# A change to a kernel

A Trainium2 kernel in raw Bass. Each change is traced through the code before it is run; then its result is given, and at the end why.

## The inputs

From the reference program:

~~~python
D_MODEL = 1024
BATCH = 1
SEQ = 512
DEPTH = 2
HEAD_DIM = 64
N_HEADS_DIL = 6
N_HEADS_DSA = 4
N_HEADS_MLA = 6
MIX_WIDTH = (N_HEADS_DIL + N_HEADS_DSA + N_HEADS_MLA) * HEAD_DIM
DILATIONS = ((128, 1), (512, 4), (2048, 16))
IDX_HEADS = 8
IDX_DIM = 64
DSA_TOPK = 256
Q_BLOCK = 128
MLA_Q_RANK = 256
MLA_KV_RANK = 128
MLA_NOPE = 64
MLA_ROPE = 32
MLA_V = 64
ROPE_THETA = 10000.0
N_BUCKETS = 32
MAX_DISTANCE = 2048
N_BIAS_HEADS = N_HEADS_DIL + N_HEADS_DSA
N_EXPERTS = 64
TOP_K = 8
EXPERT_FF = 256
SHARED_FF = 256
ROUTED_SCALE = 2.5
MOE_BLOCK = 128
DN_ALPHA = (2 * DEPTH) ** 0.25
DN_BETA = (8 * DEPTH) ** -0.25
LN_EPS = 1e-5
RMS_EPS = 1e-6
IN_SIZES = (
    N_HEADS_DIL * HEAD_DIM, N_HEADS_DIL * HEAD_DIM, N_HEADS_DIL * HEAD_DIM,
    N_HEADS_DSA * HEAD_DIM, N_HEADS_DSA * HEAD_DIM, N_HEADS_DSA * HEAD_DIM,
    IDX_HEADS * IDX_DIM, IDX_DIM, IDX_HEADS,
    MLA_Q_RANK, MLA_KV_RANK, MLA_ROPE,
)
VALUE_SEGMENTS = (2, 5)
IN_WIDTH = sum(IN_SIZES)
~~~

The reference program's inputs, by name, type and shape:

~~~text
x: float32 [1, 512, 1024]
positions: int32 [1, 512]
w_in: float32 [2, 1024, 2920]
mla_q_norm: float32 [2, 256]
mla_w_uq: float32 [2, 256, 576]
mla_kv_norm: float32 [2, 128]
mla_w_ukv: float32 [2, 128, 768]
w_out: float32 [2, 1024, 1024]
ln1_g: float32 [2, 1024]
ln1_b: float32 [2, 1024]
router_w: float32 [2, 1024, 64]
router_bias: float32 [2, 64]
exp_w1: float32 [2, 64, 1024, 256]
exp_w3: float32 [2, 64, 1024, 256]
exp_w2: float32 [2, 64, 256, 1024]
sh_w1: float32 [2, 1024, 256]
sh_w3: float32 [2, 1024, 256]
sh_w2: float32 [2, 256, 1024]
ln2_g: float32 [2, 1024]
ln2_b: float32 [2, 1024]
rel_bias: float32 [32, 10]
~~~

## The kernel

This version passes the check below. Parts that the changes do not touch are left out, as marked.

~~~python
import math
from contextlib import ExitStack
import numpy as np
import concourse.bass as bass
import concourse.mybir as mybir
from concourse.alu_op_type import AluOpType as ALU
F32 = mybir.dt.float32
I32 = mybir.dt.int32
F32R = mybir.dt.float32r
BF16 = mybir.dt.bfloat16
ACT = mybir.ActivationFunctionType
AX = mybir.AxisListType
P = 128
D, SEQ, DEPTH = 1024, 512, 2
NT = SEQ // P
KD = D // P
HD = 64
H_DIL, H_DSA, H_MLA = 6, 4, 6
# ... lines 19 to 21 left out
RQ, RKV, NOPE, ROPE = 256, 128, 64, 32
MQ = NOPE + ROPE
N_BUCKETS, MAX_DISTANCE = 32, 2048
NE, TOPK, FF, SFF = 64, 8, 256, 256
ROUTED_SCALE = 2.5
ALPHA = (2 * DEPTH) ** 0.25
# ... lines 28 to 30 left out
NEG = -1e30
TAKEN = -3e38
CAP = 100
MAX_PASSES = -(-SEQ // CAP)
NOT_ROUTED = 4096.0
ABSENT = 8192.0
PLACES = SEQ * TOPK
IDX, IDX_LOW, DEST, DEST_LOW, GATES = 0, 1, 2, 3, 4
PART = 8
# ... lines 40 to 54 left out
PEN_COLUMNS = 9 * P
SPAN = P + SEQ - 1
# ... lines 57 to 61 left out
def _constants():
# ... lines 63 to 73 left out
    absent = np.zeros((P, PART))
    absent[0, [IDX, DEST]] = ABSENT
# ... lines 76 to 78 left out
    mask = np.where(p[:, None] + (SEQ - P) - np.arange(SEQ)[None] >= 0, 0.0, NEG)
# ... lines 80 to 88 left out
def _named(ctx, nc, names):
    return {n: ctx.enter_context(nc.semaphore(n)) for n in names.split()}
def _two_views(nc, ctx, name, shape):
    at = -(-nc.sbuf_base // 32) * 32
    loaded = ctx.enter_context(nc.sbuf_tensor(name, shape, F32))
    return loaded, nc.alloc_sbuf_tensor_at(name + "_lo", shape, F32R, offset=at)
def _restart(nc, sems):
    numbers = [s.num for s in sems.values()]
# ... lines 97 to 100 left out
def _setup(nc, d, sb):
    with ExitStack() as ctx:
        S = _named(ctx, nc, "consts_in x_in table_in positions_in bias_psum bias_row bias_row_out flip0_in flip1_in flip2_in flip3_in flip4_in mask_in bias_turned bias_out bias_stored "
                            "angle quarter sines numbers tokens")
# ... lines 105 to 116 left out
        ps = ctx.enter_context(nc.psum_tensor("ps_bias", [P, 2, 512], F32))
        ps_f = [ctx.enter_context(nc.psum_tensor(f"ps_flip{i}", [P, 512], F32)) for i in range(4)]
        half = (SPAN + 1) // 2
        x_in = d["x"].rearrange("o (t p) m -> p (o t) m", p=P)
        with nc.Block() as block:
            @block.sync
            def _(sp):
# ... lines 124 to 147 left out
            def _(pe):
# ... lines 149 to 161 left out
            def _(dve):
# ... lines 163 to 169 left out
                dve.tensor_copy(sb["number"][:], once[:, P:P + CAP]).then_inc(S["numbers"], 1)
                dve.tensor_copy(sb["ones"][:], once[:, P + CAP:]).then_inc(S["numbers"], 1)
                dve.wait_ge(S["positions_in"], 32)
                parts = sb["parts"]
# ... lines 174 to 206 left out
            def _(act):
# ... lines 208 to 228 left out
def _projections(nc, d, sb, l):
# ... lines 230 to 237 left out
    with ExitStack() as ctx:
        S = _named(ctx, nc, "w_in w_hi w_lo xT_lo small_in unit_made unit_out rel_used "
                            "squares mean_squares root latent_ready dve_step q_roped k_roped pool_step kr_zero")
# ... lines 241 to 261 left out
        ps = [ctx.enter_context(nc.psum_tensor(f"pp{i}", [P, 512], F32)) for i in range(BANKS1)]
        x_sb = sb["x"]
        junk = score
        ident = sb["square"][:, 0:P]
# ... lines 266 to 270 left out
        with nc.Block() as block:
            @block.sync
            def _(sp):
# ... lines 274 to 288 left out
            def _(pe):
                waited = set()
                for u, x in enumerate(units):
# ... lines 292 to 306 left out
                    elif kind in ("rest", "dv", "sv"):
                        t = x[-1]
                        n = CHUNKS[c][1]
                        rows = slice(t * P, (t + 1) * P)
# ... lines 311 to 315 left out
                    elif kind in ("ik", "iq", "dqk", "sqk"):
                        m = x[1] % 2 if kind != "ik" else 0
                        cols = slice(m * P, (m + 1) * P)
# ... lines 319 to 369 left out
            def _(act):
# ... lines 371 to 440 left out
            def _(dve):
                steps = 0
                def step(i):
                    nonlocal steps
                    i.then_inc(S["dve_step"], 1)
                    steps += 1
                    dve.wait_ge(S["dve_step"], steps)
# ... lines 448 to 487 left out
                    step(dve.tensor_tensor(diag, diag, sb["mask"][:, SEQ - P:SEQ], ALU.add))
# ... lines 489 to 496 left out
                    dve.tensor_scalar(sb["pen"][:, PEN_AT[i]:PEN_AT[i] + w], sc, TAKEN / 2, NEG, ALU.is_gt, ALU.mult)
# ... lines 498 to 500 left out
            def _(pool):
                steps = 0
                def step(i):
                    nonlocal steps
                    i.then_inc(S["pool_step"], 1)
                    steps += 1
                    pool.wait_ge(S["pool_step"], steps)
                half = ROPE // 2
# ... lines 509 to 524 left out
def _attention(nc, d, sb, l):
# ... lines 526 to 531 left out
    with ExitStack() as ctx:
        S = _named(ctx, nc, "scores_made logits_out probs_out turned probsT_out heads_made head_out "
                            "pen_added recips w_out_in bias_in")
# ... lines 535 to 539 left out
        total = ctx.enter_context(nc.sbuf_tensor("total", [P, NU], F32))
# ... lines 541 to 545 left out
        ident = sb["square"][:, 0:P]
        o_sb = sb["o"]
        at = PEN_AT
        def q_of(kind, h, i):
            cols = slice(i * P, (i + 1) * P)
# ... lines 551 to 572 left out
        with nc.Block() as block:
            @block.sync
            def _(sp):
# ... lines 576 to 580 left out
            def _(pe):
# ... lines 582 to 614 left out
            def _(dve):
# ... lines 616 to 641 left out
            def _(act):
# ... lines 643 to 648 left out
                for u, (kind, h, i) in enumerate(units):
# ... lines 650 to 653 left out
                    act.activation(probs[:, u % NP, 0:w], neg[:, u % NS, 0:w], ACT.Exp, bias=negmax[:, u:u + 1],
                                   scale=-1.0, accum_out=total[:, u:u + 1]).then_inc(S["probs_out"], 1)
# ... lines 656 to 659 left out
            def _(pool):
# ... lines 661 to 667 left out
NORM_SEMS = "row_sum mean variance variance_eps deviation inverse centred"
# ... lines 669 to 681 left out
def _norm_variance(dve, S, st, t):
    dve.wait_ge(S["variance"], t + 1)
    dve.tensor_scalar(st[:, 3, t:t + 1], st[:, 2, t:t + 1], 1.0 / D, LN_EPS, ALU.mult, ALU.add).then_inc(S["variance_eps"], 1)
def _norm_scale(dve, S, st, shift, out, t, done):
# ... lines 686 to 689 left out
    dve.scalar_tensor_tensor(out=out, in0=out, scalar=st[:, 4, t:t + 1], in1=shift[:], op0=ALU.mult, op1=ALU.add
                             ).then_inc(done, 1)
# ... lines 692 to 699 stand in the diff
        junk = T("junk3", [P, D], BF16)
        st = T("st3", [P, 5, NT])
        gain, shift = T("gain1", [P, D]), T("shift1", [P, D])
        x1T = T("x1T", [P, KD, SEQ])
# ... lines 704 to 711 stand in the diff
        gsum = T("gsum", [P, 2, NT])
        cnt = T("cnt", [P, MAX_PASSES])
        ps = lambda name, shape: ctx.enter_context(nc.psum_tensor(name, shape, F32))
        ps_a, ps_mix, ps_x = ps("ps_a", [P, KD, P]), ps("ps_mix", [P, D]), ps("ps_x", [P, KD, P])
        ps_r, ps_c = ps("ps_r", [P, 2, NT, NE]), ps("ps_c", [P, 512])
        flat_a, flat_x = (q[:].rearrange("p k c -> p (k c)") for q in (ps_a, ps_x))
        early = SEQ - P
        square = sb["square"]
# ... lines 720 to 726 stand in the diff
                row = lambda name, n: d[name][bass.ds(l, 1)].to_broadcast([P, n])
                sp.dma_start(gain[:], row("ln1_g", D)).then_inc(S["norm_in"], 16)
                sp.dma_start(shift[:], row("ln1_b", D)).then_inc(S["norm_in"], 16)
                sp.dma_start(rb[:], row("router_bias", NE)).then_inc(S["small_in"], 16)
# ... lines 731 to 737 stand in the diff
                    sp.dma_start(d["x1_rows"][t * P:(t + 1) * P, :], x_sb[:, t, :]).then_inc(S["x1_out"], 16)
                sp.wait_ge(S["x1_out"], 64)
                sp.wait_ge(S["ahead_in"], AHEAD)
            @block.gpsimd
# ... lines 742 to 747 stand in the diff
                    if t:
                        pe.wait_ge(S["oT_out"], t)
# ... lines 750 to 752 left out
                def mix(t):
                    pe.wait_ge(S["oT_out"], t + 1)
                    if t:
                        pe.wait_ge(S["row_sum"], t)
# ... lines 757 to 775 left out
                def shared_up(q, first, last):
                    for k in range(KD):
                        mm = pe.matmul(up_bank[q][:, first:last], w13[:, q // 2, k, (q % 2) * P:(q % 2 + 1) * P],
                                       x1T[:, k, first:last], start=(k == 0), stop=(k == KD - 1))
                    return mm
                turn_o(0)
                turn_o(1)
                for t in range(NT):
# ... lines 784 to 786 left out
                    if t >= 1:
# ... lines 788 to 794 stand in the diff
                shared_up(0, 0, early)
                turn_x(NT - 1)
                pe.wait_ge(S["row_sum"], NT)
# ... lines 798 to 806 stand in the diff
                        pe.matmul(ps_r[:, 1, t, :], ones, mask[:, q, :], start=(q == 0), stop=False)
                    mm = pe.matmul(ps_r[:, 1, t, :], earlier, mask[:, t, :], start=(t == 0), stop=True)
# ... lines 809 to 823 stand in the diff
                    act.wait_ge(S["oT_made"], t + 1)
                    if t >= 2:
                        act.wait_ge(S["mixed"], t - 1)
                    act.copy(oT[:, t % 2].rearrange("p k c -> p (k c)"), flat_a).then_inc(S["oT_out"], 1)
                def copy_x(t):
                    act.wait_ge(S["x1T_made"], t + 1)
# ... lines 830 to 847 left out
            def _(dve):
                steps = 0
                def step(i):
                    nonlocal steps
                    i.then_inc(S["route_step"], 1)
                    steps += 1
                    dve.wait_ge(S["route_step"], steps)
# ... lines 855 to 874 left out
                dve.tensor_scalar(mask[:], left[:], NEG / 10, None, ALU.is_lt).then_inc(S["mask_ready"], 1)
# ... lines 876 to 881 left out
                parts = sb["parts"]
# ... lines 883 to 889 left out
                for t in range(NT):
                    o = dve.tensor_scalar(place[:, t, :], place[:, t, :], sb["row"][:, PLACE_AT + t:PLACE_AT + t + 1], None, ALU.add)
# ... lines 892 to 917 stand in the diff
class Turn:
    def __init__(self, lap, step):
        self.lap, self.step = lap, step
# ... lines 921 to 929 stand in the diff
        return self.lap * (LAP // slots) + self.step // slots + 1
# ... lines 931 to 942 left out
def _load_ahead(sp, d, sb, l, landed):
    up, down = _expert_weights(d)
    sp.dma_start(sb["w2_first"][:], down[bass.ds(l * NE, 1)].rearrange("o p j c -> p (o j) c")).then_inc(landed, 16)
    for e in range(EARLY_UP):
# ... lines 947 to 959 stand in the diff
        w13, w13_lo = ([first[:, i] for i in range(EARLY_UP)] + [other[:, i] for i in range(SLOTS - EARLY_UP)]
                       for first, other in ((sb["w13"], w13_other), (sb["w13_lo"], w13_other_lo)))
        w2, w2_lo = ([first[:]] + [other[:, i] for i in range(SLOTS - 1)]
# ... lines 963 to 976 stand in the diff
        ps_h, ps_p = ps("ps_h", [P, 4, P]), ps("ps_p", [P, 512])
        ident = sb["square"][:, 0:P]
        ident_cap = sb["square"][0:CAP, 0:CAP]
        number, ones = sb["number"][:], sb["ones"]
        posm = sb["posm"]
        HALF = KD // 2
        with nc.Block() as block:
# ... lines 984 to 990 stand in the diff
                        sp.wait_ge(S["up_made"], x.n - SLOTS + 1)
                    if x.has(-EARLY_UP):
                        sp.dma_start(w13[x.slot][:, 0], w1[e].rearrange("o p k f -> p (o k) f")).then_inc(S[f"up{x.slot}_in"], 16)
                        sp.dma_start(w13[x.slot][:, 1], w3[e].rearrange("o p k f -> p (o k) f")).then_inc(S[f"up{x.slot}_in"], 16)
                    if x.has(-SLOTS):
                        sp.wait_ge(S["down_made"], x.n - SLOTS + 1)
                    if x.has(-1):
                        sp.dma_start(w2[x.slot], w2d[e].rearrange("o p j c -> p (o j) c")).then_inc(S[f"dn{x.slot}_in"], 16)
                _laps(sp, load)
                sp.wait_ge(S["rows_turned"], NE)
                sp.wait_ge(S["up_made"], NE - SLOTS + EARLY_UP)
                sp.wait_ge(S["down_made"], NE - SLOTS + 1)
                _load_ahead(sp, d, sb, l, S["ahead_in"])
                sp.wait_ge(S["ahead_in"], AHEAD)
# ... lines 1005 to 1012 stand in the diff
                                            bass.IndirectOffsetOnAxis(ap=index[0:CAP, x.step, 0:1], axis=0),
                                            bounds_check=SEQ - 1, oob_is_err=False).then_inc(S[f"rows{x.slot}_in"], 16)
                def put(x):
# ... lines 1016 to 1050 stand in the diff
                        mm = pe.transpose(ps_t[:, k, 0:CAP], rows[0:CAP, x.slot, k::KD], ident_cap)
                    mm.then_inc(S["rows_turned"], 1)
# ... lines 1053 to 1076 left out
                def down(x):
                    b = x.slot % 2
                    pe.wait_ge(S["dn_lo"], x.n + 1)
                    pe.wait_ge(S["hidden_lo"], x.n + 1)
                    if x.has(-1):
                        pe.wait_ge(S["y_made"], x.n)
                    for c in range(2):
                        for j in range(2):
                            y_out, cols = ps_y[0:CAP, c * 512:(c + 1) * 512], slice(c * 512, (c + 1) * 512)
                            hi, lo = hiddenT_hi[:, b, j, :], hiddenT_lo[:, b, j, :]
                            w_hi, w_lo = w2_hi[:, b, j, cols], w2_lo[x.slot][:, j, cols]
                            pe.matmul(y_out, hi, w_hi, start=(j == 0), stop=False)
# ... lines 1089 to 1100 stand in the diff
                    up(x, 1)
                    if x.has(1):
                        turn_rows(x + 1)
                    if x.has(-1):
                        down(x + -1)
                _laps(pe, step)
                turn_hidden(LAST)
                down(LAST)
            @block.vector
# ... lines 1110 to 1128 stand in the diff
                    if x.has(-2):
                        dve.wait_ge(S["hidden_turned"], x.n - 1)
                    dve.tensor_tensor(hidden[0:CAP, b, :], ps_up[b][0:CAP, 1, :], silu[0:CAP, b, :], ALU.mult
                                      ).then_inc(S["hidden_ready"], 1)
                def up_lo(x, half):
                    k = slice(HALF * half, HALF * half + HALF)
                    dve.wait_ge(S["up_hi_b" if half else "up_hi_a"], x.n + 1)
                    dve.tensor_tensor(w13_lo[x.slot][:, :, k, :], w13[x.slot][:, :, k, :], w13_hi[:, :, k, :].bitcast(F32),
                                      ALU.subtract).then_inc(S["up_lo_b" if half else "up_lo_a"], 1)
# ... lines 1138 to 1141 left out
                def rows_lo(x):
                    b = x.slot % 2
                    for half, k in enumerate((slice(0, HALF), slice(HALF, KD))):
                        dve.wait_ge(S["rows_hi_b" if half else "rows_hi_a"], x.n + 1)
# ... lines 1146 to 1148 left out
                def hidden_lo(x):
                    b = x.slot % 2
# ... lines 1151 to 1171 stand in the diff
                        up_lo(x + 1, 0)
                    hide(x)
                    if x.has(1):
                        rows_lo(x + 1)
                        up_lo(x + 1, 1)
# ... lines 1177 to 1185 stand in the diff
                    k = slice(HALF * half, HALF * half + HALF)
                    if not half and x.has(-EARLY_UP):
                        act.wait_ge(S[f"up{x.slot}_in"], 32 * (x.times(SLOTS) - (1 if x.slot < EARLY_UP else 0)))
                    if x.has(-1):
                        act.wait_ge(S["up_made" if half else "half_made"], x.n)
                    act.copy(w13_hi[:, :, k, :], w13[x.slot][:, :, k, :]).then_inc(S["up_hi_b" if half else "up_hi_a"], 1)
                def dn_hi(x):
                    if x.has(-1):
                        act.wait_ge(S[f"dn{x.slot}_in"], 16 * (x.times(SLOTS) if x.slot else x.times(SLOTS) - 1))
# ... lines 1195 to 1197 left out
                def rows_hi(x):
# ... lines 1199 to 1203 left out
                    act.copy(rowsT_hi[:, b, HALF:KD, :], ps_t[:, HALF:KD, 0:CAP]).then_inc(S["rows_hi_b"], 1)
                def hidden_hi(x):
                    act.wait_ge(S["hidden_turned"], x.n + 1)
                    if x.has(-2):
                        act.wait_ge(S["down_made"], x.n - 1)
                    act.copy(hiddenT_hi[:, x.slot % 2], ps_h[:, 0:2, 0:CAP]).then_inc(S["hidden_hi"], 1)
                def gates(x):
                    act.wait_ge(S["up_made"], x.n + 1)
                    if x.has(-2):
                        act.wait_ge(S["hidden_ready"], x.n - 1)
# ... lines 1214 to 1223 stand in the diff
                rows_hi(Turn(0, 0))
                def step(x):
                    if x.has(1):
                        up_hi(x + 1, 0)
                    if x.has(-1):
                        hidden_hi(x + -1)
                    gates(x)
                    if x.has(1):
                        rows_hi(x + 1)
                        up_hi(x + 1, 1)
                    dn_hi(x)
                    if x.has(-1):
                        scaled(x + -1)
                _laps(act, step)
                hidden_hi(LAST)
                scaled(LAST)
# ... lines 1240 to 1279 stand in the diff
                for t in range(NT):
                    _norm_squares(act, S, r[:, t % 2, :], st, junk, t)
                    _norm_deviation(act, S, st, t)
            @block.vector
# ... lines 1284 to 1298 stand in the diff
                        if t == 0:
                            dve.wait_ge(S["gain2_in"], 16)
                        _norm_centre(dve, S, r[:, t % 2, :], st, gain, x[:, t, :], t)
                    if t == 1:
                        dve.wait_ge(S["shift2_in"], 16)
# ... lines 1304 to 1306 left out
def trunk(nc, d, out):
    with ExitStack() as ctx:
        T = lambda name, shape, dt=F32: ctx.enter_context(nc.sbuf_tensor(name, shape, dt))
        d["x1_rows"] = nc.dram_tensor("x1_rows", [SEQ, D], F32).ap()
# ... lines 1311 to 1313 left out
        sb = {"x": T("x_sb", [P, NT, D]),
              "mask": T("mask", [P, SEQ]), "square": T("square", [P, 3 * P]),
              "row": T("row", [P, PLACE_AT + NT]), "parts": T("parts", [P, NT, NE, PART], BF16), "rope": T("rope", [P, NT, 2, ROPE // 2]),
              "number": T("number", [P, CAP], BF16), "ones": T("ones", [P, CAP + PART], BF16), "passes": T("passes", [P, 1], I32)}
# ... lines 1318 to 1344 stand in the diff
                sp.dma_start(out.rearrange("o (t p) m -> p (o t) m", p=P), sb["x"][:]).then_inc(out_stored, 16)
                sp.wait_ge(out_stored, 16)
# ... lines 1347 to 1359 left out
~~~

## The check

Each version is built for the chip and then run in the instruction-level simulator with its race detector on. The run must end, and the outputs must be finite and agree with the reference within bounds. A version can fail by a data race, a semaphore race, a deadlock, NaN or inf, wrong values, a read of memory that it has not written, or a refusal by the build. The simulator fills memory that was never written with NaN and refuses most reads of bytes that still belong to an earlier tile.

## Change 1, to the kernel above

~~~diff
--- before.py
+++ after.py
@@ -692,8 +692,8 @@
 def _mix_and_route(nc, d, sb, l):
     with ExitStack() as ctx:
         S = _named(ctx, nc, NORM_SEMS + " norm_in small_in shared_in oT_made oT_out mixed mix_read x1_ready x1_out x1T_made x1T_out "
-                            "logits_made exps up_made silu_out gated down_made acc_ready rows_cleared "
-                            "ahead_in mask_ready pos_made pos_read route_step tables")
+                            "logits_made exps up_made silu_out gated rows_cleared scaled hot_ready picked_made index_ready "
+                            "rows0_in rows1_in rows2_in ahead_in mask_ready pos_made route_step tables")
         T = lambda name, shape, dt=F32: ctx.enter_context(nc.sbuf_tensor(name, shape, dt))
         oT = T("oT", [P, 2, KD, P])
         r = T("r", [P, 2, D])
@@ -704,8 +704,7 @@
         rw = T("rw", [P, KD, NE])
         rb = T("rb", [P, NE])
         w13 = T("sh_w13", [P, 2, KD, SFF])
-        w2 = T("sh_w2_sb", [P, 2, D])
-        act_out = T("sh_silu", [P, 2, SEQ])
+        act_out = sb["shared"]
         e, s, sel, mask = (T(n, [P, NT, NE]) for n in ("e", "s", "sel", "picked"))
         left, gate, place = sel, e, sel
         top8 = T("top8r", [P, NT, 8])
@@ -720,7 +719,8 @@
         ident, earlier, ones = square[:, 0:P], square[:, P:2 * P], square[:, 2 * P:3 * P]
         x_sb, o_sb = sb["x"], sb["o"]
         up_bank = [flat_a[:, 0:512], flat_a[:, 512:1024], ps_mix[:, 0:512], ps_mix[:, 512:1024]]
-        dn_bank = [flat_x, flat_a]
+        hot, index, expert_gate = sb["hot"], sb["index"], sb["gate"]
+        number, absent = sb["number"][:], sb["ones"]
         with nc.Block() as block:
             @block.sync
             def _(sp):
@@ -731,7 +731,6 @@
                 sp.dma_start(rw[:], d["router_w"][bass.ds(l, 1)].rearrange("o (p k) e -> p (o k) e", k=KD)).then_inc(S["small_in"], 16)
                 for j, name in enumerate(("sh_w1", "sh_w3")):
                     sp.dma_start(w13[:, j], d[name][bass.ds(l, 1)].rearrange("o (p k) f -> p (o k) f", k=KD)).then_inc(S["shared_in"], 16)
-                sp.dma_start(w2[:], d["sh_w2"][bass.ds(l, 1)].rearrange("o (m p) c -> p (o m) c", p=P)).then_inc(S["shared_in"], 16)
                 _load_ahead(sp, d, sb, l, S["ahead_in"])
                 for t in range(NT):
                     sp.wait_ge(S["x1_ready"], t + 1)
@@ -742,6 +741,14 @@
             def _(pool):
                 pool.memset(sb["rows"][:], 0.0).then_inc(S["rows_cleared"], 1)
                 pool.wait_ge(S["rows_cleared"], 1)
+                pool.wait_ge(S["x1_out"], 16 * NT)
+                for k in range(FIRST):
+                    pool.wait_ge(S["index_ready"], k + 1)
+                    pool.indirect_dma_start(sb["rows"][0:CAP, k, :], None, d["x1_rows"],
+                                            bass.IndirectOffsetOnAxis(ap=index[0:CAP, k, 0:1], axis=0),
+                                            bounds_check=SEQ - 1, oob_is_err=False).then_inc(S[f"rows{k}_in"], 16)
+                for k in range(FIRST):
+                    pool.wait_ge(S[f"rows{k}_in"], 16)
             @block.tensor
             def _(pe):
                 def turn_o(t):
@@ -788,7 +795,16 @@
                         turn_x(t - 1)
                     if t >= 2:
                         router(t - 2)
-                pe.wait_ge(S["shared_in"], 48)
+                def pick(k):
+                    pe.wait_ge(S["hot_ready"], k + 1)
+                    if k >= 2:
+                        pe.wait_ge(S["index_ready"], k - 1)
+                    out = flat_x[0:CAP, (k % 2) * 512:(k % 2) * 512 + PART]
+                    for t in range(NT):
+                        pe.matmul(out, hot[:, k % 2, t, :], sb["parts"][:, t, k, :], start=(t == 0), stop=False)
+                    pe.matmul(out, absent[:, 0:CAP], absent[:, CAP:CAP + PART], start=False, stop=True
+                              ).then_inc(S["picked_made"], 1)
+                pe.wait_ge(S["shared_in"], 32)
                 pe.wait_ge(S["x1T_out"], NT - 1)
                 pe.wait_ge(S["oT_out"], NT)
                 router(NT - 2)
@@ -798,9 +814,6 @@
                 shared_up(2, 0, early)
                 router(NT - 1)
                 shared_up(1, 0, early)
-                shared_up(3, 0, early)
-                for q in (0, 2, 1, 3):
-                    shared_up(q, early, SEQ).then_inc(S["up_made"], 1)
                 pe.wait_ge(S["mask_ready"], 1)
                 for t in range(NT):
                     for q in range(t):
@@ -809,15 +822,15 @@
                 for t in range(NT):
                     mm = pe.matmul(ps_c[:, 0:NE], ones, mask[:, t, :], start=(t == 0), stop=(t == NT - 1))
                 mm.then_inc(S["pos_made"], 1)
-                pe.wait_ge(S["gated"], 2)
-                for t in range(NT):
-                    if t >= 2:
-                        pe.wait_ge(S["acc_ready"], t - 1)
-                    for c in range(2):
-                        for m in range(2):
-                            mm = pe.matmul(dn_bank[t % 2][:, c * 512:(c + 1) * 512], act_out[:, m, t * P:(t + 1) * P],
-                                           w2[:, m, c * 512:(c + 1) * 512], start=(m == 0), stop=(m == 1))
-                    mm.then_inc(S["down_made"], 1)
+                shared_up(3, 0, early)
+                for q in (0, 2):
+                    shared_up(q, early, SEQ).then_inc(S["up_made"], 1)
+                pe.wait_ge(S["tables"], 1)
+                pick(0)
+                pick(1)
+                for q in (1, 3):
+                    shared_up(q, early, SEQ).then_inc(S["up_made"], 1)
+                pick(2)
             @block.scalar
             def _(act):
                 def copy_o(t):
@@ -892,26 +905,50 @@
                 step(o)
                 step(dve.tensor_copy(parts[:, :, :, DEST], place[:]))
                 dve.tensor_tensor(parts[:, :, :, DEST_LOW], place[:], parts[:, :, :, DEST], ALU.subtract).then_inc(S["tables"], 1)
-                for m in range(2):
+                dve.wait_ge(S["pos_made"], 1)
+                posm = sb["posm"]
+                step(dve.scalar_tensor_tensor(out=posm[:], in0=ps_r[:, 1], scalar=NOT_ROUTED, in1=mask[:],
+                                              op0=ALU.add, op1=ALU.mult))
+                step(dve.tensor_scalar(posm[:], posm[:], NOT_ROUTED, None, ALU.subtract))
+                def hots(k):
+                    if k >= 2:
+                        dve.wait_ge(S["picked_made"], k - 1)
+                    dve.tensor_tensor(hot[:, k % 2], number.unsqueeze(1).to_broadcast([P, NT, CAP]),
+                                      posm[:, :, k:k + 1].to_broadcast([P, NT, CAP]), ALU.is_equal).then_inc(S["hot_ready"], 1)
+                def indices(k):
+                    dve.wait_ge(S["picked_made"], k + 1)
+                    got = flat_x[0:CAP, (k % 2) * 512:(k % 2) * 512 + PART]
+                    dve.tensor_reduce(expert_gate[0:CAP, k:k + 1], got[:, GATES:GATES + 3], AX.X, ALU.add)
+                    with nc.allow_low_precision(reason="sums of two whole numbers below 2**14"):
+                        dve.tensor_reduce(index[0:CAP, k, :], got[:, 0:GATES].rearrange("p (v q) -> p v q", q=2),
+                                          AX.X, ALU.add).then_inc(S["index_ready"], 1)
+                def gated(m):
                     dve.wait_ge(S["silu_out"], m + 1)
                     dve.wait_ge(S["up_made"], 2 * m + 2)
                     dve.tensor_tensor(act_out[:, m, :], up_bank[m + 2], act_out[:, m, :], ALU.mult).then_inc(S["gated"], 1)
-                dve.wait_ge(S["pos_made"], 1)
-                posm = sb["posm"][:, :, 0:NE]
-                step(dve.scalar_tensor_tensor(out=posm, in0=ps_r[:, 1], scalar=NOT_ROUTED, in1=mask[:],
-                                              op0=ALU.add, op1=ALU.mult))
-                step(dve.tensor_scalar(posm, posm, NOT_ROUTED, None, ALU.subtract))
+                hots(0)
+                hots(1)
+                indices(0)
+                hots(2)
+                indices(1)
+                hots(3)
+                gated(0)
+                indices(2)
                 step(dve.tensor_reduce(cnt[:, 0:1], ps_c[:, 0:NE], AX.X, ALU.max))
                 step(dve.tensor_scalar(cnt[:, 1:2], cnt[:, 0:1], float(CAP), 1.0, ALU.is_gt, ALU.add))
                 for q in range(2, MAX_PASSES):
                     step(dve.scalar_tensor_tensor(out=cnt[:, q:q + 1], in0=cnt[:, 0:1], scalar=float(q * CAP),
                                                   in1=cnt[:, q - 1:q], op0=ALU.is_gt, op1=ALU.add))
                 step(dve.tensor_copy(sb["passes"][:], cnt[:, MAX_PASSES - 1:MAX_PASSES]))
+                gated(1)
+                dve.wait_ge(S["gated"], 2)
                 dve.wait_ge(S["x1_out"], 16 * NT)
-                for t in range(NT):
-                    dve.wait_ge(S["down_made"], t + 1)
-                    dve.scalar_tensor_tensor(out=x_sb[:, t, :], in0=x_sb[:, t, :], scalar=ALPHA, in1=dn_bank[t % 2],
-                                             op0=ALU.mult, op1=ALU.add).then_inc(S["acc_ready"], 1)
+                dve.wait_ge(S["x1T_made"], NT)
+                dve.wait_ge(S["hot_ready"], FIRST + 1)
+                for t in range(NT):
+                    o = dve.tensor_scalar(x_sb[:, t, :], x_sb[:, t, :], ALPHA, None, ALU.mult)
+                o.then_inc(S["scaled"], 1)
+                dve.wait_ge(S["scaled"], 1)
         _restart(nc, S)
 LAP = 8
 SLOTS = 4
@@ -921,9 +958,12 @@
         self.n = lap * LAP + step
         self.slot = step % SLOTS
         self.known = isinstance(lap, int)
+        self.expert = self.n % NE if self.known else self.n
     def __add__(self, k):
         s = self.step + k
         return Turn(self.lap + s // LAP, s % LAP)
+    def n_at_least(self, k):
+        return not self.known or self.n >= k
     def has(self, k):
         return not self.known or 0 <= self.n + k < NE
     def times(self, slots):
@@ -947,13 +987,14 @@
         for j in range(2):
             sp.dma_start(sb["w13"][:, e, j], up[j][bass.ds(l * NE + e, 1)].rearrange("o p k f -> p (o k) f")).then_inc(landed, 16)
 EARLY_UP = 2
+FIRST = 3
 AHEAD = (1 + 2 * EARLY_UP) * 16
 def _experts(nc, d, sb, l):
     with ExitStack() as ctx:
         S = _named(ctx, nc, "up0_in up1_in up2_in up3_in dn0_in dn1_in dn2_in dn3_in hot_ready picked_made index_ready "
                             "rows0_in rows1_in rows2_in rows3_in rows_turned rows_hi_a rows_hi_b rows_lo up_hi_a up_lo_a up_hi_b up_lo_b dn_hi dn_lo "
                             "half_made up_made silu_out hidden_ready hidden_turned "
-                            "hidden_hi hidden_lo down_made y_made y0_out y1_out y2_out y3_out shifted dma_turns ahead_in")
+                            "hidden_hi hidden_lo down_made y_made y0_out y1_out shifted dma_turns ahead_in")
         T = lambda name, shape, dt=F32: ctx.enter_context(nc.sbuf_tensor(name, shape, dt))
         w13_other, w13_other_lo = _two_views(nc, ctx, "w13_other", [P, SLOTS - EARLY_UP, 2, KD, FF])
         w2_other, w2_other_lo = _two_views(nc, ctx, "w2", [P, SLOTS - 1, 2, D])
@@ -963,14 +1004,12 @@
                      for first, other in ((sb["w2_first"], w2_other), (sb["w2_first_lo"], w2_other_lo)))
         w13_hi = T("w13_hi", [P, 2, KD, FF], F32R)
         w2_hi = T("w2_hi", [P, 2, 2, D], F32R)
-        hot = T("hot", [P, 2, NT, CAP], BF16)
-        index = T("index", [P, LAP, 2], I32)
-        gate = T("gate", [P, LAP])
+        hot, index, gate = sb["hot"], sb["index"], sb["gate"]
         rows = sb["rows"]
         silu, hidden = T("silu", [P, 2, FF]), T("hidden", [P, 2, FF])
         rowsT_hi, rowsT_lo = T("rowsT_hi", [P, 2, KD, CAP], F32R), T("rowsT_lo", [P, 2, KD, CAP], F32R)
         hiddenT_hi, hiddenT_lo = T("hiddenT_hi", [P, 2, 2, CAP], F32R), T("hiddenT_lo", [P, 2, 2, CAP], F32R)
-        y = T("y", [P, SLOTS, D])
+        y = T("y", [P, 2, D])
         ps = lambda name, shape: ctx.enter_context(nc.psum_tensor(name, shape, F32))
         ps_up = [ps(f"ps_up{i}", [P, 2, FF]) for i in range(2)]
         ps_t, ps_y = ps("ps_t", [P, KD, P]), ps("ps_y", [P, D])
@@ -984,7 +1023,6 @@
             @block.sync
             def _(sp):
                 (w1, w3), w2d = _expert_weights(d)
-                sp.wait_ge(S["dma_turns"], 3)
                 def load(x):
                     e = bass.ds(l * NE + x.n, 1)
                     if x.has(-SLOTS):
@@ -1005,8 +1043,8 @@
             @block.gpsimd
             def _(pool):
                 def gather(x):
-                    pool.wait_ge(S["index_ready"], x.n + 1)
-                    if x.has(-SLOTS):
+                    pool.wait_ge(S["index_ready"], x.n - FIRST + 1)
+                    if x.n_at_least(SLOTS):
                         pool.wait_ge(S["rows_turned"], x.n - SLOTS + 1)
                     pool.sem_inc(S["dma_turns"], 1)
                     pool.indirect_dma_start(rows[0:CAP, x.slot, :], None, d["x1_rows"],
@@ -1016,35 +1054,35 @@
                     pool.wait_ge(S["y_made"], x.n + 1)
                     pool.sem_inc(S["dma_turns"], 1)
                     pool.indirect_dma_start(d["y_rows"], bass.IndirectOffsetOnAxis(ap=index[0:CAP, x.step, 1:2], axis=0),
-                                            y[0:CAP, x.slot, :], None, bounds_check=PLACES - 1, oob_is_err=False
-                                            ).then_inc(S[f"y{x.slot}_out"], 16)
-                for k in range(3):
-                    gather(Turn(0, k))
+                                            y[0:CAP, x.slot % 2, :], None, bounds_check=PLACES - 1, oob_is_err=False
+                                            ).then_inc(S[f"y{x.slot % 2}_out"], 16)
                 def step(x):
                     if x.has(-2):
                         put(x + -2)
-                    if x.has(3):
-                        gather(x + 3)
+                    gather(x + FIRST)
                 _laps(pool, step)
                 put(LAST + -1)
                 put(LAST)
-                for s in range(SLOTS):
-                    pool.wait_ge(S[f"y{s}_out"], 16 * (NE // SLOTS))
+                for s in range(2):
+                    pool.wait_ge(S[f"y{s}_out"], 16 * (NE // 2))
+                for s in range(FIRST):
+                    pool.wait_ge(S[f"rows{s}_in"], 16 * (NE // SLOTS))
             @block.tensor
             def _(pe):
                 def pick(x):
                     b = x.slot % 2
-                    pe.wait_ge(S["hot_ready"], x.n + 1)
-                    if x.has(-1):
-                        pe.wait_ge(S["index_ready"], x.n)
+                    if x.n_at_least(FIRST + 1):
+                        pe.wait_ge(S["hot_ready"], x.n - FIRST)
+                        pe.wait_ge(S["index_ready"], x.n - FIRST)
                     for t in range(NT):
                         mm = pe.matmul(ps_p[0:CAP, 0:PART], hot[:, b, t, :],
-                                       sb["parts"][:, t, bass.ds(x.n, 1), :].rearrange("p o v -> p (o v)"),
+                                       sb["parts"][:, t, bass.ds(x.expert, 1), :].rearrange("p o v -> p (o v)"),
                                        start=(t == 0), stop=False)
                     mm = pe.matmul(ps_p[0:CAP, 0:PART], ones[:, 0:CAP], ones[:, CAP:CAP + PART], start=False, stop=True)
                     mm.then_inc(S["picked_made"], 1)
                 def turn_rows(x):
-                    pe.wait_ge(S[f"rows{x.slot}_in"], 16 * x.times(SLOTS))
+                    if x.n_at_least(FIRST):
+                        pe.wait_ge(S[f"rows{x.slot}_in"], 16 * (x.times(SLOTS) - (1 if x.slot < FIRST else 0)))
                     if x.has(-1):
                         pe.wait_ge(S["rows_lo"], x.n)
                     for k in range(KD):
@@ -1089,12 +1127,9 @@
                             pe.matmul(y_out, hi, w_lo, start=False, stop=False)
                             mm = pe.matmul(y_out, lo, w_hi, start=False, stop=(j == 1))
                     mm.then_inc(S["down_made"], 1)
-                for k in range(3):
-                    pick(Turn(0, k))
                 turn_rows(Turn(0, 0))
                 def step(x):
-                    if x.has(3):
-                        pick(x + 3)
+                    pick(x + FIRST)
                     up(x, 0)
                     if x.has(-1):
                         turn_hidden(x + -1)
@@ -1110,19 +1145,23 @@
             def _(dve):
                 def hots(x):
                     b = x.slot % 2
-                    if x.has(-2):
-                        dve.wait_ge(S["picked_made"], x.n - 1)
+                    if x.n_at_least(FIRST + 2):
+                        dve.wait_ge(S["picked_made"], x.n - FIRST - 1)
                     dve.tensor_tensor(hot[:, b], number.unsqueeze(1).to_broadcast([P, NT, CAP]),
-                                      posm[:, :, bass.ds(x.n, 1)].to_broadcast([P, NT, CAP]), ALU.is_equal
+                                      posm[:, :, bass.ds(x.expert, 1)].to_broadcast([P, NT, CAP]), ALU.is_equal
                                       ).then_inc(S["hot_ready"], 1)
                 def indices(x):
-                    dve.wait_ge(S["picked_made"], x.n + 1)
-                    if x.has(-LAP):
-                        dve.wait_ge(S[f"y{x.slot}_out"], 16 * (x + -LAP).times(SLOTS))
+                    dve.wait_ge(S["picked_made"], x.n - FIRST + 1)
+                    if x.n_at_least(LAP):
+                        dve.wait_ge(S[f"y{x.slot % 2}_out"], 16 * (x + -LAP).times(2))
                     dve.tensor_reduce(gate[0:CAP, x.step:x.step + 1], ps_p[0:CAP, GATES:GATES + 3], AX.X, ALU.add)
                     with nc.allow_low_precision(reason="sums of two whole numbers below 2**14"):
                         dve.tensor_reduce(index[0:CAP, x.step, :], ps_p[0:CAP, 0:GATES].rearrange("p (v q) -> p v q", q=2),
                                           AX.X, ALU.add).then_inc(S["index_ready"], 1)
+                def next_pass():
+                    dve.wait_ge(S["hot_ready"], NE - FIRST - 1)
+                    dve.tensor_scalar(posm[:], posm[:], float(CAP), None, ALU.subtract).then_inc(S["shifted"], 1)
+                    dve.wait_ge(S["shifted"], 1)
                 def hide(x):
                     b = x.slot % 2
                     dve.wait_ge(S["silu_out"], x.n + 1)
@@ -1151,21 +1190,14 @@
                     dve.wait_ge(S["hidden_hi"], x.n + 1)
                     dve.tensor_tensor(hiddenT_lo[:, b], ps_h[:, 0:2, 0:CAP], hiddenT_hi[:, b].bitcast(F32), ALU.subtract
                                       ).then_inc(S["hidden_lo"], 1)
-                hots(Turn(0, 0))
-                hots(Turn(0, 1))
-                indices(Turn(0, 0))
-                indices(Turn(0, 1))
-                hots(Turn(0, 2))
-                indices(Turn(0, 2))
-                hots(Turn(0, 3))
                 up_lo(Turn(0, 0), 0)
                 up_lo(Turn(0, 0), 1)
                 rows_lo(Turn(0, 0))
                 def step(x):
-                    if x.has(4):
-                        hots(x + 4)
-                    if x.has(3):
-                        indices(x + 3)
+                    if x.known and x.n + FIRST + 1 == NE:
+                        next_pass()
+                    hots(x + (FIRST + 1))
+                    indices(x + FIRST)
                     if x.has(-1):
                         hidden_lo(x + -1)
                     if x.has(1):
@@ -1177,9 +1209,6 @@
                     dn_lo(x)
                 _laps(dve, step)
                 hidden_lo(LAST)
-                dve.wait_ge(S["hot_ready"], NE)
-                dve.tensor_scalar(posm[:], posm[:], float(CAP), None, ALU.subtract).then_inc(S["shifted"], 1)
-                dve.wait_ge(S["shifted"], 1)
             @block.scalar
             def _(act):
                 def up_hi(x, half):
@@ -1214,10 +1243,11 @@
                     act.activation(silu[0:CAP, x.slot % 2, :], ps_up[x.slot % 2][0:CAP, 0, :], ACT.Silu).then_inc(S["silu_out"], 1)
                 def scaled(x):
                     act.wait_ge(S["down_made"], x.n + 1)
-                    act.wait_ge(S["index_ready"], x.n + 1)
-                    if x.has(-SLOTS):
-                        act.wait_ge(S[f"y{x.slot}_out"], 16 * (x.times(SLOTS) - 1))
-                    act.activation(y[0:CAP, x.slot, :], ps_y[0:CAP, :], ACT.Copy, scale=gate[0:CAP, x.step:x.step + 1]
+                    if x.n_at_least(FIRST):
+                        act.wait_ge(S["index_ready"], x.n - FIRST + 1)
+                    if x.has(-2):
+                        act.wait_ge(S[f"y{x.slot % 2}_out"], 16 * (x.times(2) - 1))
+                    act.activation(y[0:CAP, x.slot % 2, :], ps_y[0:CAP, :], ACT.Copy, scale=gate[0:CAP, x.step:x.step + 1]
                                    ).then_inc(S["y_made"], 1)
                 up_hi(Turn(0, 0), 0)
                 up_hi(Turn(0, 0), 1)
@@ -1240,40 +1270,45 @@
         _restart(nc, S)
 def _second_norm(nc, d, sb, l):
     with ExitStack() as ctx:
-        S = _named(ctx, nc, NORM_SEMS + " gain2_in shift2_in y0_in y1_in y2_in y3_in half_summed summed x_ready")
+        S = _named(ctx, nc, NORM_SEMS + " gain2_in shift2_in shared_in " + " ".join(f"y{t}a_in y{t}b_in" for t in range(NT)) + " half_summed summed x_ready")
         HALF = TOPK // 2
-        got = ctx.enter_context(nc.sbuf_tensor("got", [P, 2, TOPK, D], F32))
+        got = ctx.enter_context(nc.sbuf_tensor("got", [P, NT, TOPK, D], F32))
+        w2 = ctx.enter_context(nc.sbuf_tensor("sh_w2_sb", [P, 2, D], F32))
         half = ctx.enter_context(nc.sbuf_tensor("half_sum", [P, D], F32))
         r = ctx.enter_context(nc.sbuf_tensor("r5", [P, 2, D], F32))
         junk = ctx.enter_context(nc.sbuf_tensor("junk5", [P, D], F32))
         st = ctx.enter_context(nc.sbuf_tensor("st5", [P, 5, NT], F32))
         gain = ctx.enter_context(nc.sbuf_tensor("gain2", [P, D], F32))
         shift = ctx.enter_context(nc.sbuf_tensor("shift2", [P, D], F32))
-        ps = [ctx.enter_context(nc.psum_tensor(f"ps_sum{i}", [P, D], F32)) for i in range(2)]
+        ps = [ctx.enter_context(nc.psum_tensor(f"ps_sum{i}", [P, D], F32)) for i in range(NT)]
         ident = sb["square"][:, 0:P]
         x = sb["x"]
         with nc.Block() as block:
             @block.sync
             def _(sp):
                 y = d["y_rows"].rearrange("(t p s) c -> t p s c", p=P, s=TOPK)
-                for t in range(NT):
-                    if t >= 2:
-                        sp.wait_ge(S["row_sum"], t - 1)
-                    sp.dma_start(got[:, t % 2], y[t]).then_inc(S[f"y{t}_in"], 16)
+                sp.dma_start(w2[:], d["sh_w2"][bass.ds(l, 1)].rearrange("o (m p) c -> p (o m) c", p=P)).then_inc(S["shared_in"], 16)
+                for t in range(NT):
+                    sp.dma_start(got[:, t, 0:HALF], y[t, :, 0:HALF]).then_inc(S[f"y{t}a_in"], 16)
+                    sp.dma_start(got[:, t, HALF:TOPK], y[t, :, HALF:TOPK]).then_inc(S[f"y{t}b_in"], 16)
                     if t < 2:
                         tile, name = ((gain, "ln2_g"), (shift, "ln2_b"))[t]
                         sp.dma_start(tile[:], d[name][bass.ds(l, 1)].to_broadcast([P, D])).then_inc(S[("gain2_in", "shift2_in")[t]], 16)
             @block.tensor
             def _(pe):
-                for t in range(NT):
-                    pe.wait_ge(S[f"y{t}_in"], 16)
-                    if t >= 2:
-                        pe.wait_ge(S["row_sum"], t - 1)
+                pe.wait_ge(S["shared_in"], 16)
+                for t in range(NT):
                     for c in range(2):
                         cols = slice(c * 512, (c + 1) * 512)
-                        pe.matmul(ps[t % 2][:, cols], ident, x[:, t, cols], start=True, stop=False)
+                        for m in range(2):
+                            pe.matmul(ps[t][:, cols], sb["shared"][:, m, t * P:(t + 1) * P], w2[:, m, cols], start=(m == 0), stop=False)
+                        pe.matmul(ps[t][:, cols], ident, x[:, t, cols], start=False, stop=False)
+                for t in range(NT):
+                    pe.wait_ge(S[f"y{t}a_in"], 16)
+                    for c in range(2):
+                        cols = slice(c * 512, (c + 1) * 512)
                         for s in range(HALF):
-                            mm = pe.matmul(ps[t % 2][:, cols], ident, got[:, t % 2, s, cols], start=False, stop=(s == HALF - 1))
+                            mm = pe.matmul(ps[t][:, cols], ident, got[:, t, s, cols], start=False, stop=(s == HALF - 1))
                     mm.then_inc(S["summed"], 1)
             @block.scalar
             def _(act):
@@ -1284,15 +1319,15 @@
             def _(dve):
                 for t in range(NT + 1):
                     if t < NT:
-                        dve.wait_ge(S[f"y{t}_in"], 16)
-                        dve.tensor_reduce(half[:], got[:, t % 2, HALF:TOPK, :].rearrange("p s c -> p c s"), AX.X, ALU.add
+                        dve.wait_ge(S[f"y{t}b_in"], 16)
+                        dve.tensor_reduce(half[:], got[:, t, HALF:TOPK, :].rearrange("p s c -> p c s"), AX.X, ALU.add
                                           ).then_inc(S["half_summed"], 1)
                     if t:
                         _norm_variance(dve, S, st, t - 1)
                     if t < NT:
                         dve.wait_ge(S["half_summed"], t + 1)
                         dve.wait_ge(S["summed"], t + 1)
-                        dve.scalar_tensor_tensor(out=r[:, t % 2, :], in0=half[:], scalar=1.0, in1=ps[t % 2][:, :],
+                        dve.scalar_tensor_tensor(out=r[:, t % 2, :], in0=half[:], scalar=1.0, in1=ps[t][:, :],
                                                  op0=ALU.mult, op1=ALU.add, accum_out=st[:, 0, t:t + 1]
                                                  ).then_inc(S["row_sum"], 1)
                         _norm_mean(dve, S, st, t)
@@ -1318,27 +1353,30 @@
         out_stored = ctx.enter_context(nc.semaphore("out_stored"))
         _setup(nc, d, sb)
         with nc.Fori(0, DEPTH) as l:
-            with ExitStack() as routed:
-                with ExitStack() as late:
-                    right = lambda stack, name, shape, dt=F32: stack.enter_context(nc.sbuf_tensor(name, shape, dt, side="right"))
-                    with ExitStack() as mixer:
-                        M = lambda name, shape: mixer.enter_context(nc.sbuf_tensor(name, shape, F32))
-                        sb |= {"dqkT": M("dqkT", [P, 6, SEQ]), "sqkT": M("sqkT", [P, 4, SEQ]),
-                               "dv": M("dv", [P, NT, H_DIL * HD]), "sv": M("sv", [P, NT, H_DSA * HD]),
-                               "mqT": M("mqT", [P, H_MLA, SEQ]), "mkT": M("mkT", [P, H_MLA, SEQ]),
-                               "mv": M("mv", [P, NT, H_MLA * HD]), "pen": M("pen", [P, PEN_COLUMNS])}
-                        _projections(nc, d, sb, l)
-                        sb |= {"posm": right(routed, "posm", [P, NT, NE])}
-                        sb |= {"o": right(late, "o_sb", [P, NT, D]), "w_out": right(late, "w_out_sb", [P, KD, D])}
-                        _attention(nc, d, sb, l)
-                    sb["w13"], sb["w13_lo"] = _two_views(nc, routed, "w13", [P, EARLY_UP, 2, KD, FF])
-                    sb["w2_first"], sb["w2_first_lo"] = _two_views(nc, routed, "w2_first", [P, 2, D])
-                    sb["rows"] = routed.enter_context(nc.sbuf_tensor("rows", [P, SLOTS, D], F32))
-                    _mix_and_route(nc, d, sb, l)
-                passes = nc.values_load(sb["passes"][0:1, 0:1], min_val=1, max_val=MAX_PASSES)
-                with nc.Fori(0, passes) as _:
-                    _experts(nc, d, sb, l)
-            _second_norm(nc, d, sb, l)
+            with ExitStack() as kept:
+                with ExitStack() as routed:
+                    with ExitStack() as late:
+                        right = lambda stack, name, shape, dt=F32: stack.enter_context(nc.sbuf_tensor(name, shape, dt, side="right"))
+                        with ExitStack() as mixer:
+                            M = lambda name, shape: mixer.enter_context(nc.sbuf_tensor(name, shape, F32))
+                            sb |= {"dqkT": M("dqkT", [P, 6, SEQ]), "sqkT": M("sqkT", [P, 4, SEQ]),
+                                   "dv": M("dv", [P, NT, H_DIL * HD]), "sv": M("sv", [P, NT, H_DSA * HD]),
+                                   "mqT": M("mqT", [P, H_MLA, SEQ]), "mkT": M("mkT", [P, H_MLA, SEQ]),
+                                   "mv": M("mv", [P, NT, H_MLA * HD]), "pen": M("pen", [P, PEN_COLUMNS])}
+                            _projections(nc, d, sb, l)
+                            sb |= {"posm": right(routed, "posm", [P, NT, NE]), "hot": right(routed, "hot", [P, 2, NT, CAP], BF16),
+                                   "index": right(routed, "index", [P, LAP, 2], I32), "gate": right(routed, "gate", [P, LAP])}
+                            sb |= {"o": right(late, "o_sb", [P, NT, D]), "w_out": right(late, "w_out_sb", [P, KD, D])}
+                            _attention(nc, d, sb, l)
+                        sb["shared"] = kept.enter_context(nc.sbuf_tensor("shared", [P, 2, SEQ], F32))
+                        sb["w13"], sb["w13_lo"] = _two_views(nc, routed, "w13", [P, EARLY_UP, 2, KD, FF])
+                        sb["w2_first"], sb["w2_first_lo"] = _two_views(nc, routed, "w2_first", [P, 2, D])
+                        sb["rows"] = routed.enter_context(nc.sbuf_tensor("rows", [P, SLOTS, D], F32))
+                        _mix_and_route(nc, d, sb, l)
+                    passes = nc.values_load(sb["passes"][0:1, 0:1], min_val=1, max_val=MAX_PASSES)
+                    with nc.Fori(0, passes) as _:
+                        _experts(nc, d, sb, l)
+                _second_norm(nc, d, sb, l)
         with nc.Block() as block:
             @block.sync
             def _(sp):
~~~

### Trace

1. Hunks, in order.
   - Mix semaphores: adds scaled, hot_ready, picked_made, index_ready and rows0..2_in; drops down_made, acc_ready and pos_read.
   - Mix buffers: act_out becomes sb["shared"]; w2 and dn_bank go; hot, index and gate come from sb.
   - Mix SP: the sh_w2 load goes, and shared_in is now 32.
   - Mix Pool: three indirect gathers into rows slots 0..2.
   - Mix PE: pick(0..2) into the two ps_x banks; shared_up(3) moves; the down product goes.
   - Mix DVE: posm, hots 0..3, indices 0..2, gated, and x_sb scaled by ALPHA.
   - Turn: `expert`, `n_at_least`; FIRST = 3.
   - Experts: y has two slots; hots, picks, indices and gathers run ahead past NE; `next_pass` shifts posm.
   - Second norm: got holds NT tiles, ps has NT tensors, and the shared down product moves here.
   - Trunk: a `kept` stack with "shared"; hot, index and gate on the right side.

2. Are the mix picks safe in PSUM? `flat_x[0:CAP, (k % 2) * 512:...]` is bank 0 or 1 of ps_x, whose last earlier use is turn_x(3), copied out by the scalar engine. The body of router is left out, but `shared_up(q, early, SEQ)` needs x1T of tile 3 just as before, and router(3) stands before it. pick(2) returns to bank 0 behind `pe.wait_ge(S["index_ready"], k - 1)` = 1, so indices(0) has read it. indices(1) reads bank 1 meanwhile. Each pick is one chain with start on t == 0 and the absent matmul last; the Trainium skill's PSUM page makes the zero region the whole bank, and no other open group is in that bank. Closed.

3. Who writes parts before pick? PE waits `S["tables"]` = 1, raised by the DEST_LOW write, the last DVE write of the table. IDX columns come from setup. The lines that write the gate columns are left out; if they are DVE instructions they stand earlier on that engine. The absent columns and `number` also come from setup.

4. hot slots in mix: hots(0) and hots(1) raise hot_ready to 2. hots(2) overwrites slot 0 after picked_made 1, and hots(3) overwrites slot 1 after picked_made 2. posm is settled by the two `step` waits before hots(0). hots(3) is left for the experts.

5. Can mix deadlock? PE: pos_made, shared_up(3), q 0 and 2 (up_made 2), tables, pick 0, pick 1, q 1 and 3 (up_made 4), pick 2. DVE: tables precedes its pos_made wait; indices(0) needs pick(0); gated(0) needs up_made 2 and silu 1; indices(2) needs pick(2), which needs hot_ready 3, already raised. gated(1) needs up_made 4, which precedes pick(2). No cycle. The order 0, 2, 1, 3 of up_made is the old one, so silu's unseen waits keep their meaning.

6. Does scaling x_sb race? Its readers are the x1_rows stores (`x1_out` 64) and turn_x (`x1T_made` NT); both are waited. Pool gathers from DRAM after x1_out 64 and after the memset (rows_cleared), not from x_sb. Each rowsK_in is waited at 16 before the block ends.

7. Experts, first trips. Before step 0, hot slot 1 holds turn 3 and index and gate columns 0..2 are filled. PE pick(3) needs no wait: picked_made 1. DVE hots(4) writes slot 0 (pick(2) is past), hot_ready 1. indices(3) waits 3 - 3 + 1 = 1, index_ready 1. pick(4) waits hot_ready 1 and index_ready 1. hots(5) waits picked_made 5 - 3 - 1 = 1, so pick(3) has read slot 1. gather(3) waits index_ready 1. turn_rows(3) waits rows3_in 16 (times is 1); turn_rows(4) waits 16 * (2 - 1) = 16, and gather(4) is slot 0's first in this block. turn_rows(0..2) skip the wait, as their rows landed before the block.

8. A middle trip, x = 20. hots(24) waits picked_made 20 (picks 3..22). indices(23) waits 21 and y1_out 16 * 8: turn 15 is the 8th odd turn. That protects index and gate column 7 from put(15) and scaled(15). gather(23) waits index_ready 21 and rows_turned 20, so turn 19 has left slot 3. scaled(19) writes y slot 1 after y1_out 16 * 9, i.e. odd turns up to 17. Thus put(19) cannot be issued before put(17) landed, and each 16-multiple on y1_out has one meaning. The DMA page's warning about two transfers in flight on one semaphore is met the same way by rowsK_in, since gather(n + 4) waits for turn n, which waited for gather n.

9. Do two y slots close a cycle? scaled(x-1) waits for put(x-3), which Pool issues in step x-1 after gather(x+1) of step x-2. That gather needs indices(x+1), from DVE step x-2, and turn x-3. indices(x+1) needs put(x-7). Here every dependency points to an earlier step or, like gather(x+1) on indices(x+1), stays within one step and runs one way. Closed.

10. The last lap. At x = 60, `next_pass` waits hot_ready 60; hots(4..63) are exactly 60, so all reads of the old posm are over, and `shifted` is waited before hots(64) with expert 64 % 64 = 0. The body of _laps is left out, but `has(1)` would let turn_rows, up_hi, rows_hi, up_lo and rows_lo run for turn 64 if the last lap were unknown, so that lap is known and the shift is taken.

11. gather(64) waits index_ready 62 (indices 3..64) and rows_turned 61 (turn 60 left slot 0). gather(66) waits 64 and 63. Pool then waits 16 * 32 on each y semaphore; 64 puts over two give 32 each. rows0..2_in take turns 4..64, 5..65 and 6..66, sixteen each, so 256 is exact. On the final pass the extra picks match nothing or already valid rows, and the bounds check skips absent ones; rows are not used.

12. Is dma_turns still needed? The removed `sp.wait_ge(S["dma_turns"], 3)` is its only visible wait; SP's loads touch weights only, not rows or index, so no memory order is lost.

13. Second norm. ps takes 4 * 2 = 8 banks, exactly PSUM, and mix already takes eight, so nothing else is held. Per bank: m = 0 with start, m = 1, the identity times x, then four got slices, stop on the last. Only one group lives in each bank. shared is [feature, token] and w2 is "(m p) c", so the product has tokens on partitions. DVE reads ps[t] after summed t + 1 while PE is in other banks. DVE overwrites x[:, t] only after summed, and every PE read of x precedes the first summed increment in PE order.
    got halves have separate semaphores, a for PE and b for DVE. The shape [P, 4, D] agrees on both sides of each DMA.

14. Space there: got 131072, w2 8192, half 4096, r 8192, junk 4096, st 80, gain and shift 8192: 163920 bytes. With x 16384, parts 4096, shared 4096, mask 2048, square 1536 and about 1 KiB of small ones, near 193000 plus the row table, whose PLACE_AT is left out. The usable space is about 208 KiB, so some 19 KiB remain. Mix loses 8192 and gains 1696; experts lose 8192 for y and gain 4096. Attention gains 1696, and its total cannot be formed.

15. Lifetimes: shared is allocated after mixer is released and before w13, so it lies below the routed left tensors and is freed after them. hot, index and gate precede o and w_out on the right and are freed after them. Operands keep the kinds already used: two SBUF inputs starting at partition 0 for is_equal, one PSUM input for the reductions.

16. Forecast: the riskiest access is the wraparound hots(64..67) on the shifted posm together with the gathers into slots 0..2; `dve.wait_ge(S["hot_ready"], NE - FIRST - 1)`, the `rows_turned` waits and Pool's final rows waits close it. What remains is attention's space and the unseen gate writes. A pass is expected.

Verdict before the run: it passes the check (chance of passing: 86 in 100).

### Result

The version passed the check. It also gave the right result on a Trainium2 chip.

## Why change 1 passed

A near version failed with a data race:

~~~text
PsumBankConflict: PSUM bank conflict (core 0): DVE READ(ps_x) and the earlier PE WRITE(ps_x) both use PSUM bank 4, partitions 0-31, and nothing orders them: the earlier instruction is PE instruction #1590 and engine DVE is only synchronized with PE instructions through #1585.
Prior Instruction I-3705 :  PE Matmult out=[dt.float32@ps_x_set+8:[[1024, 100], [1, 8]]] in=[dt.bfloat16@ones_set+100:[[108, 128], [1, 8]], dt.bfloat16@ones_set:[[108, 128], [1, 100]]] start_tensor_calc=False stop_tensor_calc=True tile_size=(128, 128) tile_position=(0, 0)  update:S[picked_made]++1
[cut]
~~~

From that version to this one:

~~~diff
--- before.py
+++ after.py
@@ -798,5 +798,7 @@
                 def pick(k):
                     pe.wait_ge(S["hot_ready"], k + 1)
-                    out = flat_x[0:CAP, k * PART:(k + 1) * PART]
+                    if k >= 2:
+                        pe.wait_ge(S["index_ready"], k - 1)
+                    out = flat_x[0:CAP, (k % 2) * 512:(k % 2) * 512 + PART]
                     for t in range(NT):
                         pe.matmul(out, hot[:, k % 2, t, :], sb["parts"][:, t, k, :], start=(t == 0), stop=False)
@@ -916,9 +918,9 @@
                 def indices(k):
                     dve.wait_ge(S["picked_made"], k + 1)
-                    got = flat_x[0:CAP, k * PART:(k + 1) * PART]
+                    got = flat_x[0:CAP, (k % 2) * 512:(k % 2) * 512 + PART]
+                    dve.tensor_reduce(expert_gate[0:CAP, k:k + 1], got[:, GATES:GATES + 3], AX.X, ALU.add)
                     with nc.allow_low_precision(reason="sums of two whole numbers below 2**14"):
                         dve.tensor_reduce(index[0:CAP, k, :], got[:, 0:GATES].rearrange("p (v q) -> p v q", q=2),
                                           AX.X, ALU.add).then_inc(S["index_ready"], 1)
-                    step(dve.tensor_reduce(expert_gate[0:CAP, k:k + 1], got[:, GATES:GATES + 3], AX.X, ALU.add))
                 def gated(m):
                     dve.wait_ge(S["silu_out"], m + 1)
~~~

The place most easily broken is a pick written by PE while DVE still reads the one before. In the near version all three picks stood in one bank, at `flat_x[0:CAP, k * PART:(k + 1) * PART]`. The message's PE write goes to `ps_x_set+8` and raises `picked_made`, so it closes pick(1). A pick is five matmuls, NT plus one. With #1590 the last of pick(1), #1585 is the last of pick(0), which is all that `dve.wait_ge(S["picked_made"], k + 1)` gave DVE. The reader is likely a reduction of indices(0), since the message as cut does not name it.

The columns differ, but the Trainium skill's PSUM page states that two engines in one bank and quadrant collide even at disjoint columns. That rule decides the case, and the message applies it to bank 4, partitions 0-31.

Here `(k % 2) * 512` puts pick(1) in the next bank. Pick(2) returns to the first bank only after `pe.wait_ge(S["index_ready"], k - 1)`, with value 1. The gate reduction now stands before the index reduction that raises `index_ready`. The skill gives VectorE a strict FIFO, so the count covers both reads. In the near version the gate read followed that increment. The near version on a chip: not run.

The trace in hindsight. The forecast was right. Step 2 decided it: two banks, and `index_ready` 1 before pick(2) returns to bank 0. It did not name the near version's likely pair, indices(0) against pick(1), nor say why `index_ready` also covers the gate read. Recounted: 60 hots at `next_pass`, 62 for gather(64), 32 puts per y semaphore, 8 PSUM banks, 163920 bytes in the second norm.

Steps 2, 3 and 10 rested partly on left-out lines: router's body, the IDX and gate columns of parts, and _laps. The pass settles for the simulator the open doubts of step 16, attention's space and the gate writes. The right result on the chip is a separate report.

To carry over. When small matmul results are produced ahead for another engine to read, check that the next write goes to another PSUM bank or quadrant, not just other columns, or waits for the reader, and that the semaphore freeing a bank is raised by the reader's last read of it or by work ordered after that read.
